# A change to a kernel

A Trainium2 kernel in raw Bass. Each change is traced through the code before it is run; then its result is given, and at the end why.

## The inputs

From the reference program:

~~~python
D_MODEL = 1024
BATCH = 1
SEQ = 512
DEPTH = 1
ROPE_THETA = 10000.0
NORM_EPS = 1e-6
Q_BLOCK = 128
DIFF_HEADS = 4
DIFF_HEAD_DIM = 64
DIFF_V_DIM = 2 * DIFF_HEAD_DIM
DIFF_WIDTH = DIFF_HEADS * DIFF_V_DIM
DIFF_QK_COLS = DIFF_HEADS * 2 * DIFF_HEAD_DIM
MLA_HEADS = 4
MLA_NOPE = 128
MLA_ROPE = 64
MLA_V = 128
MLA_Q_RANK = 384
MLA_KV_RANK = 256
MLA_WIDTH = MLA_HEADS * MLA_V
SPLIT_SIZES = (DIFF_QK_COLS, DIFF_QK_COLS, DIFF_WIDTH, DIFF_WIDTH,
               MLA_Q_RANK, MLA_KV_RANK, MLA_ROPE, MLA_WIDTH,
               D_MODEL, D_MODEL)
IN_COLS = sum(SPLIT_SIZES)
GRID_W = 64
CTX_LEN = 256
N_MIXERS = 2
N_HY_LAYERS = (DEPTH + N_MIXERS - 1) // N_MIXERS
N_ML_LAYERS = DEPTH // N_MIXERS
EPS = 1e-6
SHORT_W = 3
HY_EMB_BANDS = 16
HY_EMB_DIM = 1 + 2 * HY_EMB_BANDS
HY_FILTER_WIDTH = 64
HY_MAX_DECAY = math.log(1e-2) / 0.3
HY_MIN_DECAY = math.log(1e-2) / 1.5
ML_INNER = 2 * D_MODEL
ML_HEADS = 4
ML_HEAD_DIM = ML_INNER // ML_HEADS
ML_QKV_BLOCK = 4
def setup_inputs(seed=0):
    out = dict(first_inputs(seed))
    for name, value in second_inputs(seed + 1).items():
        if name != "x":
            out[name + "_2"] = value
    return out
def setup_inputs(seed=0):
    import zlib
    import numpy as np
    out = dict(_drawn_inputs(seed))
    spreads = {}
    factors = {'diff_lambda_q1': 8.0,
     'diff_lambda_k1': 5.835,
     'diff_lambda_q2': 200.0,
     'diff_lambda_k2': 2.683,
     'diff_subln': 4.235,
     'mla_q_norm': 8.0,
     'mla_kv_norm': 8.0,
     'mod_b_2': 3.383,
     'norm_g_2': 8.0,
     'final_g_2': 19.799,
     'hy_b_in_2': 8.0,
     'hy_sc_b_2': 8.0,
     'hy_f_b1_2': 8.0,
     'hy_f_b2_2': 7.698,
     'hy_f_b3_2': 7.082,
     'hy_freq_2': 8.0,
     'hy_b_out_2': 200.0,
     'ffn_conv_b_2': 59.027}
    for name, (base, spread) in spreads.items():
        noise = np.random.default_rng([zlib.crc32(name.encode()), seed]).standard_normal(out[name].shape)
        drawn = base * np.exp(spread * noise) if base else spread * noise
        out[name] = jnp.asarray(drawn.astype(out[name].dtype))
    for name, factor in factors.items():
        out[name] = (out[name] * factor).astype(out[name].dtype)
    return out
~~~

## The kernel

This version passes the check below. Parts that the changes do not touch are left out, as marked.

~~~python
from contextlib import ExitStack
import math
import numpy as np
import concourse.bass as bass
from concourse import mybir
F32 = mybir.dt.float32
BF16 = mybir.dt.bfloat16
F32R = mybir.dt.float32r
I32 = mybir.dt.int32
ALU = mybir.AluOpType
ACT = mybir.ActivationFunctionType
AX = mybir.AxisListType
P = 128
SEQ, D = 512, 1024
TT = SEQ // P
KD = D // P
NORM_EPS = 1e-6
HEADS = 4
HALF = 32
UNITS = 2 * HEADS
Q_RANK, KV_RANK = 384, 256
KQ, KKV = Q_RANK // P, KV_RANK // P
# ... lines 23 to 27 left out
ROWS, COLS = SEQ // 64, 64
# ... lines 29 to 42 left out
MASKED = 1e30
# ... lines 44 to 50 stand in the diff
UQ_W, UKV_W = 768, 1024
MOD_DVE = 2 * D // MOD_DVE_COLS
# ... lines 53 to 55 left out
PI_3 = float(np.float32(TWO_PI - PI_1 - PI_2))
ROUNDER = 1.5 * 2.0 ** 23
# ... lines 58 to 64 stand in the diff
    _at += _n
N_SMALL = _at
EARLY = {}
_at = 0
for _name, _n in (("pos_emb", SEQ), ("f_w1", FW), ("f_w2", FW), ("f_w3", 2 * FW)):
# ... lines 70 to 74 left out
for _name, _n in (("inv_freq", HALF), ("lam", 4 * 64)):
# ... lines 76 to 87 left out
LAT_W = (Q_RANK + KV_RANK + 2 * HALF) // 2
PIECE = SLOT // 4
NET_AFTER = (2, 4, 7)
# ... lines 91 to 98 stand in the diff
        if name not in sems:
            sems[name] = ctx.enter_context(nc.semaphore(name))
        return sems[name]
    with ctx:
# ... lines 103 to 115 left out
        def part(ap):
            pitch, n = ap.ap[0]
            first, column = divmod(ap.offset, pitch)
            a, b, twin = next(x for x in twins[ap.tensor.name] if x[0] <= column < x[1])
            return bass.AP(twin, first * (b - a) + column - a, [[b - a, n]] + [list(x) for x in ap.ap[1:]])
        x_sb = sb_twice("x_sb", [P, TT, D])
        hT = sb_twice("hT", [P, KD, SEQ])
        ring = sb_twice("ring", [P, RING, SLOT])
        mod_g = sb("mod_g", [P, 2, D])
        row = sb_twice("row", [P, D])
        small = sb("small", [P, N_SMALL])
# ... lines 127 to 134 left out
        bank = [ctx.enter_context(nc.psum_tensor(f"bank{i}", [P, 512], F32))[:, :] for i in range(8)]
        def at(kb, n, tiles=None):
            ap = arena[:, int(kb * 256):int(kb * 256) + n]
            return ap if tiles is None else ap.rearrange("p (a b) -> p a b", a=tiles)
        ident = small[:, SMALL["ident"]]
        def sm(name, i, parts=P):
            c = SMALL[name].start + i
            return small[0:parts, c:c + 1]
        qT = at(0, 2048, HEADS)
        kT = at(8, 2048, HEADS)
        dv = at(16, 2048, TT)
# ... lines 146 to 152 left out
        lat = at(54, TT * 704, TT)
# ... lines 154 to 156 left out
        roped = [at(75, 2048, TT), at(83, 2048, TT)]
        kr2 = at(83, TT * P, TT)
        qr = at(85, 1024, TT)
# ... lines 160 to 170 stand in the diff
        o_sq = at(73, 512, TT)
        o_tok = [at(107, 512, TT), at(109, 512, TT)]
        sgd = at(91, KD * SEQ, KD)
# ... lines 174 to 176 left out
        norm_row = at(48, D)
# ... lines 178 to 187 left out
        ones_sq = at(74, P)
# ... lines 189 to 217 left out
        x_low = x_sb[:].rearrange("p a (b c) -> p (a b) c", c=SEQ)
# ... lines 219 to 224 left out
        SS, RS, SS_L, RS_L, SS_H, RS_H, SS2, RS2 = 0, 4, 8, 16, 24, 32, 40, 44
        MHALF, ONE, NLAM, CSILU, RNORM, SUBLN = 64, 68, 69, 70, 78, 86
        def st(c, n=1, parts=P):
            return stat[0:parts, c:c + n]
# ... lines 229 to 241 left out
        FIRST_MGATE = len(pieces)
        pieces += [(C_MGATE, j, "fill_done", 4) for j in range(4)]
        FIRST_GATE = len(pieces)
        pieces += [(C_GD0, j, "fill_done", j + 5) for j in range(4)]
        pieces += [((C_GD1, C_GM0, C_GM1)[j // 4], j % 4, "gate_done", j + 1) for j in range(12)]
        FIRST_PD = len(pieces)
        pieces += [(C_PD + j // 4, j % 4, "merge_done", 2 * (j + 1)) for j in range(8)]
        FIRST_WO = len(pieces)
# ... lines 250 to 257 left out
        FIRST_UP = len(pieces)
# ... lines 259 to 272 left out
        def piece_parts(p):
            c, j = pieces[p][0:2]
            high = ring[:, RING - 1, (p % PIECES) * PIECE:(p % PIECES + 1) * PIECE]
            if c in BY_TOKENS or c >= C_DOWN:
                n = 2 * (LAT_W if c in (C_LAT0, C_LAT1) else 512)
                return chunk(c)[:, j * n:(j + 1) * n], high[:, 0:n]
            if c == C_UQ:
                return chunk(c)[:, j * UQ_W:(j + 1) * UQ_W], high[:, 0:UQ_W]
            if c == C_UKV:
                return (chunk(c)[:, 0:KKV * UKV_W].rearrange("p (k f) -> p k f", k=KKV)[:, :, j * 512:(j + 1) * 512],
                        high.rearrange("p (k f) -> p k f", k=KKV))
            if c in (C_PD, C_PM):
                return (chunk(c).rearrange("p (k f) -> p k f", k=HEADS)[:, :, j * 2 * P:(j + 1) * 2 * P],
                        high.rearrange("p (k f) -> p k f", k=HEADS))
            return (chunk(c).rearrange("p (k f) -> p k f", k=KD)[:, :, j * P:(j + 1) * P],
                    high.rearrange("p (k f) -> p k f", k=KD))
# ... lines 289 to 294 left out
        for c, _, name, count in pieces:
            chunk_used[c] = (name, count)
        def low_at(tag, k):
            return {"n1": 0, "n2": KD, "n3": 2 * KD}[tag] + k + 1
# ... lines 299 to 307 left out
        FILL_BANK = (7, 5, 5, 5, 5, 5, 5, 3)
# ... lines 309 to 322 left out
        def in_bank(i):
            return bank[(4, 0)[i // 4 % 2] + i % 4]
        def taps(d, n):
            return at((32, 0)[n] + 8 * d, 2048, 4)
# ... lines 327 to 334 stand in the diff
                    name, count = chunk_used[before[-1]]
# ... lines 336 to 346 stand in the diff
                if c == C_WO0:
                    sp.wait_ge(sem("merge_done"), KD)
                    sp.dma_start(fout, stream_d[C_FOUT][:, 0:2 * D]).then_inc(sem("fout_in"), 16)
            for m in range(TT):
                sp.dma_start(x_sb[:, m, :], spill_d[m * P:(m + 1) * P, :]).then_inc(sem(f"x_in{m}"), 16)
# ... lines 352 to 365 left out
        def _(pe):
            held = {}
            def take(b, name, count):
                if b in held and held[b] != (name, count):
                    pe.wait_ge(sem(held[b][0]), held[b][1])
                held[b] = (name, count)
# ... lines 372 to 375 left out
            def product3(out, lefts, rights, start=True, stop=True, terms=((0, 0), (0, 1), (1, 0))):
                passes = [(part(l[i]), part(r[j])) for i, j in terms
                          for l, r in zip(lefts, rights)]
                for n, (l, r) in enumerate(passes):
                    ins = nc.tensor.matmul(out, l, r, start=start and n == 0, stop=stop and n == len(passes) - 1)
                return ins
            def turn(b, blocks, first=0):
                for n, x in enumerate(blocks, first):
                    ins = nc.tensor.transpose(bank[b][0:x.shape[1], n * P:(n + 1) * P], x, ident)
                return ins
# ... lines 386 to 393 left out
                            pe.wait_ge(sem("piece_high"), p + i + 1)
# ... lines 395 to 402 left out
                    pe.wait_ge(sem("piece_low"), p + i + 1)
                    for k in range(KD):
                        if i == 0:
                            pe.wait_ge(sem("input_split"), low_at(tag, k))
# ... lines 407 to 411 left out
            def split_tile(p, low_input, b, name, out, count):
                pe.wait_ge(sem("piece_low"), p + 1)
                take(b, out, count)
                low, high = piece_parts(p)
                product3(bank[b], [(high[:, k, :], low[:, k, :]) for k in range(KD)],
                         [(hT[:, k, :], low_input[:, k, :]) for k in range(KD)]).then_inc(sem(name), 1)
            def tok(k, m):
                return hT[:, k, m * P:(m + 1) * P]
            def cols(c, k, a, n, width=512):
# ... lines 421 to 461 stand in the diff
                    low, high = piece_parts(p + q)
                    tokens = slice(m * P, (m + 1) * P)
# ... lines 464 to 468 left out
                    pe.wait_ge(sem("piece_low"), p + q + 1)
# ... lines 470 to 479 left out
                    pe.wait_ge(sem("piece_low"), p + n_pieces)
# ... lines 481 to 496 left out
            def turn_roped(t):
                pe.wait_ge(sem("rope_out"), 4 * t + 4)
                for h in range(HEADS):
# ... lines 500 to 505 stand in the diff
            turn_roped(1)
            def turn_latents(m):
                if m == 2:
                    pe.wait_ge(sem("kr_ready"), 1)
                    take(0, "lat_out", KQ + 1)
                    turn(0, [kr2[:, t, :] for t in range(TT)]).then_inc(sem("lat_turned"), 1)
# ... lines 512 to 519 left out
            def two_parts(piece, k, s):
                low, high = piece
                return (high[:, k, s], low[:, k, s]) if k is not None else (high[:, s], low[:, s])
            pe.wait_ge(sem("lat_low"), KQ)
            pe.wait_ge(sem("piece_low"), FIRST_UQ + KQ)
            uq = [piece_parts(FIRST_UQ + k) for k in range(KQ)]
            for m in range(TT):
                tokens = slice(m * P, (m + 1) * P)
# ... lines 528 to 535 left out
            pe.wait_ge(sem("piece_low"), FIRST_UKV + 1)
            ukv = [piece_parts(FIRST_UKV + j) for j in range(2)]
            for h in range(HEADS):
                if h == 2:
                    pe.wait_ge(sem("qr_out"), TT)
                    for b in range(2):
                        take(b, "qrT_out", b + 1)
                        turn(b, [qr[:, m, b * P:(b + 1) * P] for m in range(TT)]).then_inc(sem("qr_turned"), 1)
# ... lines 544 to 550 stand in the diff
                    pe.wait_ge(sem("qk_out"), 8)
# ... lines 552 to 584 left out
                ins.then_inc(sem("scores_done"), 1)
# ... lines 586 to 598 left out
                        pe.wait_ge(sem("piece_high"), FIRST_MGATE + q + 1)
# ... lines 600 to 603 left out
                    pe.wait_ge(sem("piece_low"), FIRST_MGATE + 4)
                    ins = product3(bank[b], lefts, rights, start=False, terms=((0, 1),))
                else:
                    pe.wait_ge(sem("piece_low"), FIRST_GATE + u - 4 + 1)
# ... lines 608 to 646 left out
                    split_tile(p, x_low, b, "gate_done", "gate_out", i + 1)
# ... lines 648 to 652 left out
                    pe.wait_ge(sem("piece_high"), p + 1)
# ... lines 654 to 656 left out
                    pe.wait_ge(sem("piece_low"), p + 1)
                    product3(bank[b], *pairs, start=False, terms=((0, 1), (1, 0))).then_inc(sem("gate_done"), 1)
            scores(0)
            pe.wait_ge(sem("piece_low"), FIRST_UKV + 2)
# ... lines 661 to 694 left out
            for i in range(2 * KD):
# ... lines 696 to 700 left out
                    pe.wait_ge(sem("piece_low"), FIRST_PD + i // 2 + 1)
                low, high = piece_parts(FIRST_PD + i // 2)
# ... lines 703 to 706 left out
            def modulation(j):
# ... lines 708 to 714 stand in the diff
# ... lines 715 to 743 left out
                            pe.wait_ge(sem("piece_high"), p + k // 2 + 1)
# ... lines 745 to 750 left out
                                pe.wait_ge(sem("piece_low"), p + k // 2 + 1)
# ... lines 752 to 804 left out
            def table(res):
                return res, (fwd_tab[:, res, :], fwd_tab[:, RES + res, :])
# ... lines 807 to 935 left out
            with nc.tensor.Fori(0, 2 * KF - first, 8) as done:
                for t in range(8):
                    i = first + t
                    pe.wait_ge(sem("piece_low"), done + (FIRST_UP + i + 1))
# ... lines 940 to 943 left out
                    low, high = piece_parts(FIRST_UP + i)
# ... lines 945 to 951 left out
        def _(act):
            def wait(name, count):
                act.wait_ge(sem(name), count)
# ... lines 955 to 962 stand in the diff
                    name, count = piece_done(p - PIECES)
                    wait(name, 2 * past + count)
                low, high = piece_parts(p)
                copy(part(high), low).then_inc(sem("piece_high"), 1)
            squares = [0]
            def square(x, c, name, i, scratch=junk):
                if squares[0]:
                    wait("squares_done", squares[0])
# ... lines 971 to 991 stand in the diff
                nc.scalar.activation(net[0][rows, :], net[1][rows, :], ACT.Sin).then_inc(sem("net_out"), 1)
                if i == 2:
                    wait("net_out", 3)
                    copy(part(h3T), net[0]).then_inc(sem("net_out"), 1)
# ... lines 996 to 1006 stand in the diff
                    ins = nc.scalar.activation(qT[:, i, :], bank[i], ACT.Identity, scale=-DIFF_SCALE)
# ... lines 1008 to 1015 stand in the diff
# ... lines 1016 to 1030 left out
            for k in range(KQ):
# ... lines 1032 to 1038 stand in the diff
                if i == KQ:
                    copy(krT, bank[0]).then_inc(sem("lat_out"), 1)
# ... lines 1041 to 1066 left out
            def exps(u, maps=(0, 1)):
                latent = u >= HEADS
                base = 32 * (u % 2)
                for a in maps[0:1] if latent else maps:
# ... lines 1071 to 1075 left out
                    for i in range(TT):
# ... lines 1077 to 1079 left out
                        nc.scalar.activation(p, bank[b][:, c:c + n], ACT.Exp, bias=sums[:, base + 4 * a + i:base + 4 * a + i + 1],
                                             scale=-1.0,
                                             accum_out=sums[:, base + 8 + 4 * a + i:base + 9 + 4 * a + i]).then_inc(sem("exp_out"), 1)
            def output_squares(u):
# ... lines 1084 to 1087 left out
                for m in range(TT):
                    ins = nc.scalar.activation(o_sq[:, m, :], o[:, m, :], ACT.Square, accum_out=st(c + m))
# ... lines 1090 to 1096 stand in the diff
                    wait("p_turned", n + 1)
                    if n >= 2:
                        wait("pv_done", n - 1)
                    copy(pT[i % 2][:, 0:(i + 1) * P], bank[5 + i % 2][:, 0:(i + 1) * P]).then_inc(sem("pT_out"), 1)
# ... lines 1101 to 1120 left out
            fill_out(0)
# ... lines 1122 to 1128 stand in the diff
                        output_squares(u)
# ... lines 1130 to 1135 left out
            act.dma_start(early, early_d).then_inc(sem("early_in"), 16)
            split_high(FIRST_GATE + 6)
            split_high(FIRST_GATE + 7)
            wait("mod_pool_done", MOD_POOL)
            for i in range(12):
# ... lines 1141 to 1153 stand in the diff
            act.dma_start(bias_row, rows_d[3:4, :]).then_inc(sem("filter_rows_in"), 16)
            wait("gate_done", 12)
            for m in range(TT):
                act.dma_start(x_sb[:, m, :], x_d[m * P:(m + 1) * P, :]).then_inc(sem(f"x_in{m}"), 16)
# ... lines 1158 to 1385 left out
        def _(pool):
            steps = [0]
            def wait(name, count):
                pool.wait_ge(sem(name), count)
            def link(ins):
                steps[0] += 1
                ins.then_inc(sem("pool_step"), 1)
                pool.wait_ge(sem("pool_step"), steps[0])
# ... lines 1394 to 1399 left out
            def rsqrt_sum(dst, src, left, name):
                link(nc.gpsimd.tensor_scalar(st(dst), st(src), 1.0 / D, st(left), ALU.mult, ALU.add))
                nc.gpsimd.tensor_tensor(st(dst), st(dst), st(MHALF), ALU.pow).then_inc(sem(name), 1)
            link(nc.gpsimd.memset(st(MHALF, 4), -0.5))
            nc.gpsimd.memset(st(ONE), 1.0).then_inc(sem("one_ready"), 1)
# ... lines 1405 to 1423 stand in the diff
                rsqrt(RS_L + 4, SS_L + 4, 4, KV_RANK, "roots")
# ... lines 1425 to 1427 left out
            def subtract(low, high):
                return nc.gpsimd.tensor_tensor(part(low), low, part(high), ALU.subtract)
            def split_low(p, past=0):
                wait("piece_high", past + (p + 1))
                subtract(*piece_parts(p)).then_inc(sem("piece_low"), 1)
# ... lines 1433 to 1438 stand in the diff
                w = modw_pool[j % 2]
                wait(f"modw_in{j % 2}", 16 * (j // 2 + 1))
# ... lines 1441 to 1455 left out
                    wait("probs_ready", 4)
# ... lines 1457 to 1470 stand in the diff
            def z_product(c):
# ... lines 1472 to 1559 left out
        def _(dve):
            steps = [0]
            V = nc.vector
            def wait(name, count):
                dve.wait_ge(sem(name), count)
            def link(ins):
                steps[0] += 1
                ins.then_inc(sem("dve_step"), 1)
                dve.wait_ge(sem("dve_step"), steps[0])
            def split_low(p):
                wait("piece_high", p + 1)
                low, high = piece_parts(p)
                V.tensor_tensor(part(low), low, part(high), ALU.subtract).then_inc(sem("piece_low"), 1)
            def wrap(r, a, k, quarter):
# ... lines 1574 to 1578 left out
                link(V.scalar_tensor_tensor(out=r, in0=k, scalar=-PI_3, in1=r, op0=ALU.mult, op1=ALU.add))
# ... lines 1580 to 1596 stand in the diff
            for m in range(TT):
                ins = V.tensor_scalar(ang[:, m * HALF:(m + 1) * HALF], rowed[:, ROWED["inv_freq"]], posf[:, m:m + 1], None, ALU.mult)
            link(ins)
            for i, t in enumerate((sin_t, cos_t)):
                wrap(t, ang, rope_tmp[:, 0:128], i).then_inc(sem("angle_ready"), 1)
# ... lines 1602 to 1607 stand in the diff
            V.tensor_reduce(sums[:, 62:64], prod, AX.X, ALU.add).then_inc(sem("lambda_sums"), 1)
            def net_layer(i):
# ... lines 1610 to 1617 left out
# ... lines 1618 to 1626 stand in the diff
                        link(ins)
                ins.then_inc(sem("mod_dve_done"), 1)
# ... lines 1629 to 1641 stand in the diff
                return V.tensor_tensor(out[:, 0:n - past], src[:, past:n], rope_tmp[:, past:n], ALU.add)
            def rope_key():
# ... lines 1644 to 1647 left out
                src, out = by_pair(lat[:, :, 640:704]), by_pair(kr2[:, :, 0:64])
                t4 = rope_tmp[:, 0:TT * 64].rearrange("p (m two c) -> p m two c", m=TT, two=2)
                V.tensor_tensor(t4[:, :, 0:1], src[:, :, 1:2], angles(nsin_t), ALU.mult)
                link(V.tensor_tensor(t4[:, :, 1:2], src[:, :, 0:1], angles(sin_t), ALU.mult))
# ... lines 1652 to 1667 stand in the diff
            rope_key().then_inc(sem("kr_ready"), 1)
            wait("roots", TT + 2)
# ... lines 1670 to 1675 left out
            for i in range(KQ + KKV):
                high, low, norm = (cqT, cq_low, sm("q_norm", i)) if i < KQ else (ckvT, ckv_low, sm("kv_norm", i - KQ))
# ... lines 1678 to 1732 left out
            def gate_output(u):
                h, o = u % HEADS, o_tok[u % 2]
                wait("o_read", u + 1)
                if u < HEADS:
                    wait("roots", TT + 2 + u + 1)
                    r = st(RS_H + 4 * (u % 2), 4).unsqueeze(2).broadcast_to([P, TT, P])
                    link(V.tensor_tensor(o, o, r, ALU.mult))
# ... lines 1740 to 1746 stand in the diff
                high, low = ((qn, dv) if u >= HEADS else (qT, kT))
                high, low = high[:, u % HEADS, :], low[:, u % HEADS, :]
                wait("oT_out", u + 1)
                V.tensor_tensor(part(low), low, part(high), ALU.subtract).then_inc(sem("oT_low"), 1)
# ... lines 1751 to 1768 left out
            split_output(UNITS - 4)
# ... lines 1770 to 1789 stand in the diff
# ... lines 1790 to 1906 left out
                    V.tensor_tensor(part(x[:, k, :]), x[:, k, :], part(hT[:, k, :]), ALU.subtract).then_inc(sem("input_split"), 1)
            def step(ins):
                steps[0] += 1
                ins.then_inc(sem("dve_step"), 1)
                return steps[0]
            def after(n):
                dve.wait_ge(sem("dve_step"), n)
# ... lines 1914 to 2142 left out
    return np.concatenate([np.arange(res, SEQ, RES) for res in range(RES)])
# ... lines 2144 to 2160 left out
    return np.concatenate([fwd, inv, minus], axis=1).astype(np.float32)
def _by_feature(v, n):
    return v.reshape(n, P).T
def kernel(**inputs):
# ... lines 2165 to 2219 left out
    small = np.zeros((P, N_SMALL), f32)
# ... lines 2221 to 2244 left out
    masks[:, 0, :] = np.eye(P)
# ... lines 2246 to 2252 stand in the diff
    }
    arrays = {k: np.ascontiguousarray(v) for k, v in arrays.items()}
    nc = _bacc.Bacc("TRN2", target_bir_lowering=False, num_devices=1)
# ... lines 2256 to 2263 stand in the diff
~~~

## The check

Each version is built for the chip and then run in the instruction-level simulator with its race detector on. The run must end, and the outputs must be finite and agree with the reference within bounds. A version can fail by a data race, a semaphore race, a deadlock, NaN or inf, wrong values, a read of memory that it has not written, or a refusal by the build. The simulator fills memory that was never written with NaN and refuses most reads of bytes that still belong to an earlier tile.

## Change 1, to the kernel above

~~~diff
--- before.py
+++ after.py
@@ -44,7 +44,9 @@
 MOD_POOL_COLS = 128
 MOD_POOL = 4 * D // MOD_POOL_COLS
 MOD_DVE_COLS = 256
-MOD_AFTER = (9, 11, 13, 15, 16, 17, 18, 19)
+MOD_EARLY = 3
+MOD_AFTER = (10, 12, 15, 17, 19)
+SGD_AFTER = 13
 ROOTS_AFTER = (11, 21, 23, 25, 27)
 PAUSE_AFTER = 17
 GATE_PIECES = ((), (), (0,), (1,), (2,), (3,), (4, 5), ())
@@ -58,7 +60,7 @@
 PI_BELOW = float(np.nextafter(np.float32(math.pi), np.float32(0)))
 SMALL = {}
 _at = 0
-for _name, _n in (("ident", P), ("norm_in", KD), ("norm_g1", KD), ("norm_g2", KD), ("q_norm", KQ), ("kv_norm", KKV),
+for _name, _n in (("norm_in", KD), ("ident", P), ("norm_g1", KD), ("norm_g2", KD), ("q_norm", KQ), ("kv_norm", KKV),
                   ("hy_b_in", 24), ("hy_sc_w", 72), ("hy_sc_b", 24), ("conv_w", 9 * KF), ("conv_b", KF),
                   ("cond", KD), ("mod_b", 4 * KD), ("minus_t", TT), ("f_b", 3), ("freq", 1), ("subln", 1)):
     SMALL[_name] = slice(_at, _at + _n)
@@ -91,8 +93,8 @@
 PIECES = 4
 def slot_of(c):
     return RING - 1 if c == C_FOUT else (c if c < C_FOUT else c - 1) % (RING - 1)
-def build_program(nc, x_d, pos_d, stream_d, mod_d, mod_b_d, small_d, early_d, rowed_d, masks_d,
-                  tables_d, deltas_d, rows_d, spill_d, norm_row_d, mod_spill_d, out_d):
+def build_program(nc, x_d, xT_d, pos_d, stream_d, mod_d, mod_b_d, small_d, early_d, rowed_d, masks_d,
+                  tables_d, deltas_d, rows_d, spill_d, norm_row_d, mod_spill_d, rs_row_d, out_d):
     ctx = ExitStack()
     sems = {}
     def sem(name):
@@ -160,11 +162,14 @@
         dgate = at(75, 2048, TT)
         mgate = at(83, 2048, TT)
         modw_dve = [at(65, 2048, KD), at(75, 2048, KD)]
+        modw_early = [at(24 + 8 * j, 2048, KD) for j in range(MOD_EARLY)]
         modw_pool = [at(99, 1024, KD), at(103, 1024, KD)]
-        x1_norm = at(75, TT * D, TT)
+        x_tok = at(75, TT * D, TT)
+        rs_row = at(48, SEQ)
         mod_back = at(75, 4 * D)
         rowed = at(107, N_ROWED)
         cos_t, sin_t, nsin_t = (at(109 + 0.5 * i, 128) for i in range(3))
+        cos_rs, sin_rs, nsin_rs = (at(66 + 0.5 * i, 128) for i in range(3))
         probs1 = [at(54, 1280), at(59, 1280)]
         probs2 = at(64, 1280)
         pT = [at(69, 512), at(71, 512)]
@@ -327,8 +332,6 @@
         block = ctx.enter_context(nc.Block())
         @block.sync
         def _(sp):
-            for m in range(TT):
-                sp.dma_start(x_sb[:, m, :], x_d[m * P:(m + 1) * P, :]).then_inc(sem(f"x_in{m}"), 16)
             def load_chunk(c):
                 before = [b for b in range(c) if slot_of(b) == slot_of(c)]
                 if before:
@@ -336,11 +339,20 @@
                     sp.wait_ge(sem(name), count)
                 n = {C_UQ: KQ * UQ_W, C_UKV: KKV * UKV_W}.get(c, SLOT)
                 sp.dma_start(chunk(c)[:, 0:n], stream_d[c][:, 0:n]).then_inc(sem(f"chunk_landed{slot_of(c)}"), 16)
-            for p in range(PIECES):
+            for k in range(2):
+                sp.dma_start(x_low[:, k, :], xT_d[:, k * SEQ:(k + 1) * SEQ]).then_inc(sem(f"half_landed{k}"), 16)
+                sp.dma_start(piece_parts(0)[0][:, k * 512:(k + 1) * 512],
+                             stream_d[C_DQ][:, k * 512:(k + 1) * 512]).then_inc(sem(f"half_landed{k}"), 16)
+            for p in range(1, PIECES):
+                sp.dma_start(x_low[:, 2 * p:2 * p + 2, :],
+                             xT_d[:, 2 * p * SEQ:(2 * p + 2) * SEQ].rearrange("p (k t) -> p k t", k=2)).then_inc(sem(f"first_landed{p}"), 16)
                 sp.dma_start(piece_parts(p)[0], stream_d[C_DQ][:, p * PIECE:(p + 1) * PIECE]).then_inc(sem(f"first_landed{p}"), 16)
+            sp.dma_start(small[:, KD:], small_d[:, KD:]).then_inc(sem("constants_in"), 16)
             sp.dma_start(rowed, rowed_d).then_inc(sem("constants_in"), 16)
             sp.dma_start(pos_sb[:], pos_d).then_inc(sem("constants_in"), 16)
             sp.dma_start(masks[:], masks_d.rearrange("p (a b) -> p a b", a=2)).then_inc(sem("constants_in"), 16)
+            for m in range(TT):
+                sp.dma_start(x_tok[:, m, :], x_d[m * P:(m + 1) * P, :]).then_inc(sem(f"x_in{m}"), 16)
             for c in range(C_DK, C_HYO + 2):
                 if c != C_FOUT:
                     load_chunk(c)
@@ -421,41 +433,36 @@
                 return chunk(c)[:, k * width + a:k * width + a + n]
             def keep_running(b, n=512):
                 nc.tensor.matmul(bank[b][:, 0:n], ident, small[:, 0:n], start=True, stop=True)
-            pe.wait_ge(sem("small_in"), 16)
-            for _ in range(3):
-                keep_running(7)
-            for m in range(TT):
-                if m == 2:
-                    keep_running(7)
-                pe.wait_ge(sem("n1_scaled"), m + 1)
-                for k in range(4):
-                    if m == 0:
-                        take(k, "input_split", low_at("n1", k))
-                    ins = nc.tensor.transpose(bank[k][:, m * P:(m + 1) * P], x1_norm[:, m, k * P:(k + 1) * P], ident)
-                    if m == TT - 1:
-                        ins.then_inc(sem("n1_turned"), 1)
+            pe.wait_ge(sem("dve_step"), 1)
+            for n in (512, 512, 256):
+                nc.tensor.matmul(bank[7][:, 0:n], row[:, 0:P], row[:, 0:n], start=True, stop=True)
             def first_chunk():
-                for k in range(KD):
-                    pe.wait_ge(sem("n1_high"), k + 1)
-                    if k % 2 == 0:
-                        pe.wait_ge(sem("piece_high"), k // 2 + 1)
-                    high = piece_parts(k // 2)[1][:, k % 2 * 512:k % 2 * 512 + 512]
+                for q in range(PIECES):
+                    low, high = piece_parts(q)
+                    for i in range(2):
+                        k = 2 * q + i
+                        pe.wait_ge(sem("n1_high"), k + 1)
+                        if k == 0:
+                            pe.wait_ge(sem("half_high"), 1)
+                        else:
+                            pe.wait_ge(sem("piece_high"), q + 1)
+                        for m in range(TT):
+                            if k == 0:
+                                take(4 + m, "rope_out", m + 1)
+                            product3(bank[4 + m], [(tok(k, m),)], [(high[:, i * 512:(i + 1) * 512],)],
+                                     start=k == 0, stop=False, terms=((0, 0),))
+                    for i in range(2):
+                        k = 2 * q + i
+                        pe.wait_ge(sem("input_split"), low_at("n1", k))
+                        for m in range(TT):
+                            tokens = slice(m * P, (m + 1) * P)
+                            product3(bank[4 + m], [(None, x_low[:, k, tokens])], [(high[:, i * 512:(i + 1) * 512], None)],
+                                     start=False, stop=False, terms=((1, 0),))
+                    pe.wait_ge(sem("piece_low"), q + 1)
                     for m in range(TT):
-                        if k == 0:
-                            take(4 + m, "rope_out", m + 1)
-                        product3(bank[4 + m], [(tok(k, m),)], [(high,)], start=k == 0, stop=False, terms=((0, 0),))
-                    if k + 4 < KD:
-                        take(k, "input_split", low_at("n1", k + 4))
-                        turn(k, [x1_norm[:, m, (k + 4) * P:(k + 5) * P] for m in range(TT)]).then_inc(sem("n1_turned"), 1)
-                for q in range(PIECES):
-                    pe.wait_ge(sem("piece_low"), q + 1)
-                    pe.wait_ge(sem("input_split"), low_at("n1", 2 * q + 1))
-                    low, high = piece_parts(q)
-                    for m in range(TT):
-                        tokens = slice(m * P, (m + 1) * P)
-                        product3(bank[4 + m], [(hT[:, 2 * q + i, tokens], x_low[:, 2 * q + i, tokens]) for i in range(2)],
-                                 [(high[:, i * 512:(i + 1) * 512], low[:, i * 512:(i + 1) * 512]) for i in range(2)],
-                                 start=False, stop=q == PIECES - 1, terms=((0, 1), (1, 0))).then_inc(sem("in_done"), 1)
+                        product3(bank[4 + m], [(tok(2 * q + i, m), None) for i in range(2)],
+                                 [(None, low[:, i * 512:(i + 1) * 512]) for i in range(2)],
+                                 start=False, stop=q == PIECES - 1, terms=((0, 1),)).then_inc(sem("in_done"), 1)
             def project_tokens(p, n_pieces, width, b0, name, held_by, inputs, high_part, low_part, by_tile=0,
                                between=None, last_between=None):
                 def piece_product(q, m):
@@ -500,6 +507,7 @@
                     i = 4 * t + h
                     take(i % 4, "qk_out", i + 1)
                     turn(i % 4, [roped[t][:, m, h * P:(h + 1) * P] for m in range(TT)]).then_inc(sem("qk_turned"), 1)
+            pe.wait_ge(sem("constants_in"), 64)
             turn_roped(0)
             input_chunk(3, LAT_W)
             input_chunk(4, LAT_W)
@@ -544,7 +552,7 @@
                 take(4 + h, "latk_out", h + 1)
                 product3(bank[4 + h], [two_parts(ukv[0], k, slice(h * P, (h + 1) * P)) for k in range(KKV)],
                          [(ckvT[:, k, :], ckv_low[:, k, :]) for k in range(KKV)]).then_inc(sem("latk_done"), 1)
-            pe.wait_ge(sem("constants_in"), 48)
+            pe.wait_ge(sem("constants_in"), 64)
             def scores(u):
                 latent, h = u >= HEADS, u % HEADS
                 if u == 0:
@@ -708,7 +716,7 @@
                 if j == 0:
                     pe.wait_ge(sem("mod_back_in"), 16)
                     pe.wait_ge(sem("mod_dve_done"), MOD_DVE)
-                    pe.wait_ge(sem("ones_ready"), 1)
+                    pe.wait_ge(sem("one_ready"), 2)
                     take(3, "modc_read", 1)
                 for c in range(j * KD, (j + 1) * KD):
                     ins = nc.tensor.matmul(bank[3][:, c:c + 1], mod_sum(c), st(ONE), start=True, stop=True)
@@ -955,8 +963,15 @@
             def copy(out, in_):
                 return nc.scalar.activation(out, in_, ACT.Copy)
             def split_high(p, past=0):
+                if p == 0:
+                    for k in range(2):
+                        wait(f"half_landed{k}", 32)
+                        s = slice(k * 512, (k + 1) * 512)
+                        low, high = piece_parts(p)
+                        copy(part(high[:, s]), low[:, s]).then_inc(sem("piece_high" if k else "half_high"), 1)
+                    return
                 if p < PIECES:
-                    wait(f"first_landed{p}", 16)
+                    wait(f"first_landed{p}", 32)
                 else:
                     chunk_landed(act, pieces[p][0], 4 * past)
                 if p >= PIECES:
@@ -971,21 +986,19 @@
                 squares[0] += 1
                 assert squares[0] == squares_at(name, i)
                 nc.scalar.activation(scratch[:, 0:x.shape[1]], x, ACT.Square, accum_out=st(c)).then_inc(sem("squares_done"), 1)
-            act.dma_start(small[:], small_d).then_inc(sem("small_in"), 16)
+            act.dma_start(small[:, 0:KD], small_d[:, 0:KD]).then_inc(sem("gain_in"), 16)
+            for p in range(PIECES):
+                split_high(p)
             for m in range(TT):
                 wait(f"x_in{m}", 16)
-                square(x_sb[:, m, :], SS + m, "n1", m)
-            split_high(0)
-            split_high(1)
-            for k in range(KD):
-                wait("n1_turned", k + 1)
-                nc.scalar.activation(part(hT[:, k, :]), bank[k % 4], ACT.Identity, scale=sm("norm_in", k)).then_inc(sem("n1_high"), 1)
-                if k in (1, 3):
-                    split_high(2 + k // 2)
+                square(x_tok[:, m, :], SS + m, "n1", m)
+            wait("constants_in", 64)
             nc.scalar.activation(st(CSILU, KD), small[:, SMALL["cond"]], ACT.Silu).then_inc(sem("cond_ready"), 1)
             for i, t in enumerate((sin_t, cos_t)):
                 wait("angle_ready", i + 1)
                 nc.scalar.activation(t, t, ACT.Sin).then_inc(sem("rope_table"), 1)
+                if i == 0:
+                    split_high(4)
             def net_out(i):
                 wait("net_angle", i + 1)
                 rows = slice(0, FW if i < 2 else P)
@@ -996,11 +1009,9 @@
             def input_out(i):
                 wait("in_done", in_done_at(i))
                 m = i % 4
-                if i < 12:
-                    copy(dv[:, m, :], in_bank(i)).then_inc(sem("in_out"), 1)
-                else:
-                    c = LAT_W * (i // 4 - 3)
-                    copy(lat[:, m, c:c + LAT_W], in_bank(i)[:, 0:LAT_W]).then_inc(sem("in_out"), 1)
+                c = LAT_W * (i // 4 - 3)
+                dst, src = (dv[:, m, :], in_bank(i)) if i < 12 else (lat[:, m, c:c + LAT_W], in_bank(i)[:, 0:LAT_W])
+                nc.scalar.activation(dst, src, ACT.Identity, scale=st(RS + m)).then_inc(sem("in_out"), 1)
             def qk_out(i):
                 wait("qk_turned", i + 1)
                 if i < 4:
@@ -1008,8 +1019,9 @@
                 else:
                     ins = copy(kT[:, i - 4, :], bank[i - 4])
                 ins.then_inc(sem("qk_out"), 1)
-            for p in range(4, 15):
+            for p in range(5, 15):
                 split_high(p)
+            wait("roots", TT)
             for i in range(8, 12):
                 input_out(i)
             for i in range(4):
@@ -1032,7 +1044,7 @@
                 split_high(FIRST_UQ + k)
             def dgate_out(m):
                 wait("dgate_done", tile_done(4, m))
-                nc.scalar.activation(dgate[:, m, :], bank[4 + m], ACT.Silu).then_inc(sem("dgate_out"), 1)
+                nc.scalar.activation(dgate[:, m, :], bank[4 + m], ACT.Silu, scale=st(RS + m)).then_inc(sem("dgate_out"), 1)
             dgate_out(0)
             dgate_out(1)
             for i in range(KQ + KKV):
@@ -1090,7 +1102,11 @@
                 ins.then_inc(sem("o_ss"), 1)
             def fill_out(u):
                 wait("fill_done", u + 1)
-                copy(mgate[:, u, :] if u < 4 else sgd[:, u - 4, :], bank[FILL_BANK[u]]).then_inc(sem("fill_out"), 1)
+                if u < TT:
+                    ins = nc.scalar.activation(mgate[:, u, :], bank[FILL_BANK[u]], ACT.Identity, scale=st(RS + u))
+                else:
+                    ins = copy(sgd[:, u - 4, :], bank[FILL_BANK[u]])
+                ins.then_inc(sem("fill_out"), 1)
             def probs_out(u):
                 for i in range(TT):
                     n = 4 * u + i
@@ -1122,7 +1138,7 @@
             for u in range(UNITS):
                 probs_out(u)
                 if u == HEADS:
-                    nc.scalar.activation(mgate, mgate, ACT.Silu).then_inc(sem("mgate_ready"), 1)
+                    nc.scalar.activation(mgate, mgate, ACT.Silu).then_inc(sem("gates_ready"), 1)
                 if u + 1 < UNITS:
                     exps(u + 1)
                     if u < HEADS:
@@ -1141,13 +1157,14 @@
                 if i - 2 in NET_AFTER:
                     net_out(NET_AFTER.index(i - 2))
                 split_high(FIRST_GATE + 8 + i)
-                wait("gate_done", i + 1)
+                wait("gate_scaled", i + 1 + (i >= 6))
                 dst = sgd[:, 4 + i, :] if i < 4 else sgm[:, i - 4, :]
                 nc.scalar.activation(dst, bank[i % 4], ACT.Sigmoid).then_inc(sem("gate_out"), 1)
                 if i in (1, 2):
                     output_out(UNITS - 3 + i)
-                if i == 2:
-                    nc.scalar.activation(sgd[:, 0:4, :], sgd[:, 0:4, :], ACT.Sigmoid).then_inc(sem("sgd_ready"), 1)
+                if i == 6:
+                    wait("gate_scaled", 7)
+                    nc.scalar.activation(sgd[:, 0:4, :], sgd[:, 0:4, :], ACT.Sigmoid).then_inc(sem("gates_ready"), 1)
             act.dma_start(norm_row, rows_d[0:1, :].partition_broadcast(P).rearrange("p a d -> p (a d)")).then_inc(sem("norm_row_in"), 16)
             wait("o_ready", UNITS)
             wait("mod_spilled", 16 * MOD_POOL // 2)
@@ -1405,19 +1422,28 @@
             for m in range(TT):
                 wait("squares_done", squares_at("n1", m))
                 rsqrt(RS + m, SS + m, 1, D, "roots")
+            wait("roots", TT)
+            pool.dma_start(rs_row_d.rearrange("a (m p) -> p (a m)", p=P), st(RS, TT),
+                           allow_slow_non_contiguous=True).then_inc(sem("rs_row_moved"), 16)
+            link(nc.gpsimd.memset(mod_g[:], 0.0))
+            pool.dma_start(mod_g[0:1, :, :].rearrange("p a b -> p (a b)"), mod_b_d).then_inc(sem("mod_b_in"), 16)
             C = MOD_POOL_COLS
             def load_pool(j):
                 pool.dma_start(modw_pool[j % 2], mod_d[:, j * 1024:(j + 1) * 1024].rearrange("p (k c) -> p k c", k=KD)).then_inc(sem(f"modw_in{j % 2}"), 16)
-            def load_dve(j):
-                if j == 0:
+            def dve_weights(j):
+                a = MOD_POOL * 1024 + j * 2048
+                return mod_d[:, a:a + 2048].rearrange("p (k c) -> p k c", k=KD)
+            def load_early(j):
+                pool.dma_start(modw_early[j], dve_weights(j)).then_inc(sem("mod_b_in"), 16)
+            def load_dve(i):
+                if i == 0:
                     wait("pT_out", 4 * UNITS)
                     wait("pv_done", 4 * UNITS)
-                elif j == 1:
+                elif i == 1:
                     wait("o_ready", UNITS)
                 else:
-                    wait("mod_dve_done", j - 1)
-                a = MOD_POOL * 1024 + j * 2048
-                pool.dma_start(modw_dve[j % 2], mod_d[:, a:a + 2048].rearrange("p (k c) -> p k c", k=KD)).then_inc(sem(f"modw_in{j % 2}"), 16)
+                    wait("mod_dve_done", MOD_EARLY + i - 1)
+                pool.dma_start(modw_dve[i % 2], dve_weights(MOD_EARLY + i)).then_inc(sem(f"modw_in{i % 2}"), 16)
             def latent_roots():
                 wait("squares_done", squares_at("lat", 7))
                 rsqrt(RS_L, SS_L, 4, Q_RANK, "roots")
@@ -1433,6 +1459,8 @@
             wait("lambda_sums", 1)
             load_pool(0)
             load_pool(1)
+            for j in range(MOD_EARLY):
+                load_early(j)
             wait("cond_ready", 1)
             cb = st(CSILU, KD).unsqueeze(2).broadcast_to([P, KD, C])
             for j in range(MOD_POOL):
@@ -1457,14 +1485,15 @@
                 for h in range(HEADS):
                     if j == ROOTS_AFTER[1 + h]:
                         head_roots(h)
-            link(nc.gpsimd.memset(mod_g[:], 0.0))
-            pool.dma_start(mod_g[0:1, :, :].rearrange("p a b -> p (a b)"), mod_b_d).then_inc(sem("mod_b_in"), 16)
+            wait("rs_row_moved", 16)
+            wait("scores_done", UNITS)
+            pool.dma_start(rs_row, rs_row_d.partition_broadcast(P).rearrange("p a d -> p (a d)")).then_inc(sem("rs_row_moved"), 16)
             load_dve(0)
             load_dve(1)
             wait("o_turned", UNITS)
-            nc.gpsimd.memset(ones_sq, 1.0).then_inc(sem("ones_ready"), 1)
-            for j in range(2, MOD_DVE):
-                load_dve(j)
+            nc.gpsimd.memset(ones_sq, 1.0).then_inc(sem("one_ready"), 1)
+            for i in range(2, MOD_DVE - MOD_EARLY):
+                load_dve(i)
             def hid_low_out(j):
                 wait("hid_high", j + 1)
                 subtract(hid[:, j, :], hid_high(j)).then_inc(sem("hid_low"), 1)
@@ -1580,17 +1609,18 @@
                 if quarter:
                     link(V.tensor_scalar(r, r, math.pi / 2, None, ALU.add))
                 return V.tensor_scalar(r, r, PI_BELOW, -PI_BELOW, ALU.min, ALU.max)
-            for m in range(TT):
-                wait("roots", m + 1)
-                V.tensor_scalar(x1_norm[:, m, :], x_sb[:, m, :], st(RS + m), None, ALU.mult).then_inc(sem("n1_scaled"), 1)
-            split_low(0)
-            for k in range(KD):
-                wait("n1_high", k + 1)
-                V.scalar_tensor_tensor(out=part(x_low[:, k, :]), in0=bank[k % 4], scalar=sm("norm_in", k), in1=part(hT[:, k, :]),
-                                       op0=ALU.mult, op1=ALU.subtract).then_inc(sem("input_split"), 1)
-            for p in range(1, PIECES):
+            link(V.memset(row[:, 0:SEQ], 1.0))
+            wait("gain_in", 16)
+            for p in range(PIECES):
+                for k in (2 * p, 2 * p + 1):
+                    wait(f"first_landed{p}" if p else f"half_landed{k}", 32)
+                    V.tensor_scalar(part(hT[:, k, :]), x_low[:, k, :], sm("norm_in", k), None, ALU.mult).then_inc(sem("n1_high"), 1)
+                for k in (2 * p, 2 * p + 1):
+                    wait("n1_high", k + 1)
+                    V.scalar_tensor_tensor(out=part(x_low[:, k, :]), in0=x_low[:, k, :], scalar=sm("norm_in", k),
+                                           in1=part(hT[:, k, :]), op0=ALU.mult, op1=ALU.subtract).then_inc(sem("input_split"), 1)
                 split_low(p)
-            wait("constants_in", 48)
+            wait("constants_in", 64)
             ang = nsin_t
             posf = sums[:, 0:TT]
             link(V.tensor_copy(posf, pos_sb[:]))
@@ -1602,6 +1632,9 @@
             wait("rope_table", 1)
             wait("angle_ready", 2)
             link(V.tensor_scalar(nsin_t, sin_t, -1.0, None, ALU.mult))
+            def by_root(out, t):
+                rs = st(RS, TT).unsqueeze(2).broadcast_to([P, TT, HALF])
+                return V.tensor_tensor(out.rearrange("p (m c) -> p m c", m=TT), t.rearrange("p (m c) -> p m c", m=TT), rs, ALU.mult)
             lam = rowed[:, ROWED["lam"]].rearrange("p (a b c) -> p a b c", a=2, b=2)
             prod = rope_tmp[:, 0:128].rearrange("p (a c) -> p a c", a=2)
             link(V.tensor_tensor(prod, lam[:, :, 0, :], lam[:, :, 1, :], ALU.mult))
@@ -1618,9 +1651,14 @@
                 wrap(r, a, k, 0).then_inc(sem("net_angle"), 1)
             def mod_chunk(j):
                 C = MOD_DVE_COLS
-                wait(f"modw_in{j % 2}", 16 * (MOD_POOL // 2 + j // 2 + 1))
+                if j < MOD_EARLY:
+                    w = modw_early[j]
+                    wait("mod_b_in", 16 * (1 + MOD_EARLY))
+                else:
+                    i = j - MOD_EARLY
+                    w = modw_dve[i % 2]
+                    wait(f"modw_in{i % 2}", 16 * (MOD_POOL // 2 + i // 2 + 1))
                 acc = mod_g[:].rearrange("p a b -> p (a b)")[:, j * C:(j + 1) * C]
-                w = modw_dve[j % 2]
                 for k in range(KD):
                     ins = V.scalar_tensor_tensor(out=acc, in0=w[:, k, :], scalar=st(CSILU + k), in1=acc, op0=ALU.mult, op1=ALU.add)
                     if k < KD - 1:
@@ -1629,13 +1667,14 @@
             def table(t, m, groups, halves):
                 v = t[:, m * HALF:(m + 1) * HALF]
                 return v.unsqueeze(1).broadcast_to([P, groups * halves, HALF])
-            def rope_tile(out, src, m, groups, past=0):
+            def rope_tile(out, src, m, groups, past=0, tables=(nsin_t, sin_t, cos_t)):
+                nsin, sin, cos = tables
                 o3 = src.rearrange("p (g c) -> p g c", c=HALF)
                 t3 = rope_tmp[:, 0:groups * 64].rearrange("p (g two c) -> p two g c", two=2, c=HALF)
                 s4 = src.rearrange("p (g two c) -> p two g c", two=2, c=HALF)
-                V.tensor_tensor(t3[:, 0], s4[:, 1], table(nsin_t, m, groups, 1), ALU.mult)
-                link(V.tensor_tensor(t3[:, 1], s4[:, 0], table(sin_t, m, groups, 1), ALU.mult))
-                link(V.tensor_tensor(o3, o3, table(cos_t, m, groups, 2), ALU.mult))
+                V.tensor_tensor(t3[:, 0], s4[:, 1], table(nsin, m, groups, 1), ALU.mult)
+                link(V.tensor_tensor(t3[:, 1], s4[:, 0], table(sin, m, groups, 1), ALU.mult))
+                link(V.tensor_tensor(o3, o3, table(cos, m, groups, 2), ALU.mult))
                 n = groups * 64
                 if past:
                     V.tensor_tensor(out[:, n - past:n], src[:, 0:past], rope_tmp[:, 0:past], ALU.add)
@@ -1652,16 +1691,28 @@
                 link(V.tensor_tensor(out, src, angles(cos_t).broadcast_to([P, TT, 2, HALF]), ALU.mult))
                 link(V.tensor_tensor(out, out, t4, ALU.add))
                 return V.tensor_copy(kr2[:, :, 64:128], kr2[:, :, 0:64])
+            split_low(4)
+            wait("roots", TT)
+            by_root(nsin_rs, nsin_t)
+            by_root(sin_rs, sin_t)
             wait("rope_table", 2)
-            for p in range(4, 8):
+            link(by_root(cos_rs, cos_t))
+            for p in range(5, 8):
                 split_low(p)
             for i in range(8):
                 wait("in_done", in_done_at(i))
                 wait("rope_out", i) if i else wait("lambda_sums", 1)
-                rope_tile(roped[i // 4][:, i % 4, :], in_bank(i), i % 4, 8).then_inc(sem("rope_out"), 1)
+                rope_tile(roped[i // 4][:, i % 4, :], in_bank(i), i % 4, 8,
+                          tables=(nsin_rs, sin_rs, cos_rs)).then_inc(sem("rope_out"), 1)
+                if i == 4:
+                    wait("cond_ready", 1)
+                    mod_chunk(0)
                 split_low(8 + i)
+            mod_chunk(1)
             for p in range(16, 24):
                 split_low(p)
+                if p == 19:
+                    mod_chunk(2)
             wait("rope_out", 8)
             wait("in_out", 12)
             wait("qk_turned", 8)
@@ -1740,7 +1791,7 @@
                     wait("dgate_out", TT)
                     g = dgate
                 else:
-                    wait("mgate_ready", 1)
+                    wait("gates_ready", 1)
                     g = mgate
                 V.tensor_tensor(o, o, g[:, :, h * P:(h + 1) * P], ALU.mult).then_inc(sem("o_ready"), 1)
             def split_output(u):
@@ -1770,20 +1821,30 @@
             output(UNITS - 1)
             gate_output(UNITS - 1)
             split_output(UNITS - 3)
-            wait("mod_b_in", 16)
-            wait("cond_ready", 1)
+            def scale_gate(i):
+                wait("gate_done", i + 1)
+                V.tensor_tensor(bank[i % 4], bank[i % 4], rs_row, ALU.mult).then_inc(sem("gate_scaled"), 1)
             for p in range(FIRST_GATE + 6, FIRST_PD + 4):
+                if p == FIRST_GATE + 8:
+                    wait("rs_row_moved", 32)
+                if p >= FIRST_GATE + 8:
+                    scale_gate(p - FIRST_GATE - 8)
                 split_low(p)
-                if p in (FIRST_GATE + 8, FIRST_GATE + 9):
-                    split_output(p - FIRST_GATE + UNITS - 10)
+                if p - FIRST_GATE == SGD_AFTER:
+                    wait("fill_out", UNITS)
+                    first_four = sgd[:, 0:4, :]
+                    V.tensor_tensor(first_four, first_four, rs_row.unsqueeze(1).broadcast_to([P, 4, SEQ]),
+                                    ALU.mult).then_inc(sem("gate_scaled"), 1)
+                if p in (FIRST_GATE + 9, FIRST_GATE + 10):
+                    split_output(p - FIRST_GATE + UNITS - 11)
                 if p - FIRST_GATE - 7 in NET_AFTER:
                     net_layer(NET_AFTER.index(p - FIRST_GATE - 7))
                 if p - FIRST_GATE in MOD_AFTER:
-                    mod_chunk(MOD_AFTER.index(p - FIRST_GATE))
+                    mod_chunk(MOD_EARLY + MOD_AFTER.index(p - FIRST_GATE))
             wait("net_out", 4)
             V.tensor_tensor(part(h3T[FW:P, :]), net[0][FW:P, :], part(h3T[FW:P, :]), ALU.subtract).then_inc(sem("h3_ready"), 1)
             wait("gate_out", 12)
-            wait("sgd_ready", 1)
+            wait("gates_ready", 2)
             for d in range(KD):
                 wait("merge_done", d + 1)
                 V.tensor_tensor(sgd[:, d, :], sgd[:, d, :], bank[d], ALU.mult).then_inc(sem("merge_out"), 1)
@@ -2246,7 +2307,7 @@
     masks[:, 1, :] = np.where(np.arange(P)[None, :] > np.arange(P)[:, None], MASKED, 0.0)
     rows = np.stack([a["norm_final"], a["hy_b_out_2"][0], a["final_g_2"], a["hy_bias_2"][0]])
     arrays = {
-        "x_in": a["x"][0], "pos_in": np.ascontiguousarray(a["positions"][0].reshape(TT, P).T.astype(np.int32)),
+        "x_in": a["x"][0], "xT_in": a["x"][0].T.reshape(KD, P, SEQ).transpose(1, 0, 2).reshape(P, KD * SEQ), "pos_in": np.ascontiguousarray(a["positions"][0].reshape(TT, P).T.astype(np.int32)),
         "weights_in": stream, "mod_w_in": mod, "mod_b_in": a["mod_b_2"][:, by_use[4 * D:]], "small_in": small, "early_in": early,
         "rowed_in": rowed, "masks_in": masks.reshape(P, 2 * P).astype(ml_dtypes.bfloat16),
         "tables_in": _transform_tables(), "deltas_in": deltas, "rows_in": rows,
@@ -2256,8 +2317,9 @@
     args = [nc.dram_tensor(k, v.shape, mybir.dt.from_np(v.dtype), kind="ExternalInput").ap() for k, v in arrays.items()]
     out = nc.dram_tensor("y_out", (SEQ, D), F32, kind="ExternalOutput").ap()
     spill = nc.dram_tensor("x_spill", (SEQ, D), F32, kind="Internal").ap()
+    rs_row = nc.dram_tensor("rs_row", (1, SEQ), F32, kind="Internal").ap()
     mod_spill = nc.dram_tensor("mod_spill", (P, 4 * D), F32, kind="Internal").ap()
     norm_row = nc.dram_tensor("norm_row", (1, D), F32, kind="Internal").ap()
-    build_program(nc, *args, spill, norm_row, mod_spill, out)
+    build_program(nc, *args, spill, norm_row, mod_spill, rs_row, out)
     r = _run(nc, [arrays], core_ids=[0])
     return r.results[0]["y_out"].reshape(1, SEQ, D)
~~~

### Trace

1. Hunks, in order.
- Constants: `MOD_EARLY = 3`, five-entry `MOD_AFTER`, `SGD_AFTER = 13`. `norm_in` moves to the head of SMALL.
- Signature gains `xT_d` and `rs_row_d`.
- Views: `modw_early` at 24/32/40, `x_tok` 75-91, `rs_row` 48-50, `cos_rs/sin_rs/nsin_rs` 66-67.5.
- SP: x transposed into `x_low`, paired with pieces; `half_landed`, `first_landed`; `small[:, KD:]`; `constants_in` reaches 64.
- PE: transposes gone, `first_chunk` rewritten, `row` dummies, new constants waits, `one_ready` 2.
- ACT: piece 0 in halves, squares on `x_tok`, RS as scale, `gates_ready`, `gate_scaled`.
- Pool: RS row through DRAM, early `mod_g`, early weight loads.
- DVE: gain and split of x, scaled rope tables, `scale_gate`, early `mod_chunk`.
- Host: `xT_in`, `rs_row`.

2. Algebra. RMS scaling is per token, so leaving it out of hT requires it on every consumer. Does one miss it? DQ and DK get it through `by_root` tables (rope is linear). DV and both latents get `scale=st(RS + m)` in `input_out`; the rope key is cut from `lat`, already scaled. The diff gate gets it in `dgate_out`, mgate in `fill_out` for u < 4 (token tiles). The first four feature gates get it through `sgd[:, 0:4]` times `rs_row`, the twelve others through `scale_gate`. All are covered before any nonlinearity.

3. First loads. `half_landed{k}` gets two DMAs of 16, and its waits are for the full 32; likewise `first_landed{p}`. No partial count is used, as the Trainium skill's DMA page demands. `x_low` k holds columns k*512..+512 of `xT_d`, and the host's reshape (KD,P,SEQ), transpose (1,0,2) gives feature k*128+p at partition p. The gain is waited by `gain_in` 16, one DMA. `small[:, KD:]` is covered by 64 in `constants_in`, four DMAs of 16. The printed waits on DVE, ACT and PE all say 64.

4. DVE split, p=0: waits `half_landed0` 32, writes `part(hT[:,0])`, `n1_high` 1; k=1 gives 2. Then `wait("n1_high", k + 1)` guards the read of hT, and `x_low` is overwritten in place by x*g - high, `input_split` 1, 2. `split_low(0)` waits `piece_high` 1, which ACT raises only on the second half; ACT is strict FIFO, so the first half precedes it. p=3 ends with `n1_high` 8, `piece_low` 4. Closed.

5. PE `first_chunk`. k=0 waits `half_high` 1, k=1 `piece_high` 1. `terms=((0,0),)` uses tok and high; `((1,0),)` takes `l[1]=x_low`, `r[0]=high`; `((0,1),)` takes tok and low. The None entries are never picked. start is only at k=0, stop at q=3. in_done rises 4 per q, 16 in total as before. High of piece q is last read before those increments, so a slot reuse keyed to them remains safe. The dummy writes bank 7 from `row` columns 0-511, set by the memset at `dve_step` 1; bank 7 is then started afresh on the same queue.

6. Does another writer touch `row` while the dummy reads it? `square` writes `junk`, whose definition is left out. If it aliased `row` there would be a race; nothing printed says so. Likewise, uses of `keep_running` (it reads `ident`) between first chunk and the new constants wait fall in left-out lines, as would any residual wait on `small_in`.

7. Circular wait among ACT, DVE and PE at the start? ACT does pieces 0-3, squares, constants, Silu, then `angle_ready` 1, Sin, `split_high(4)`. DVE reaches the angles after `split_low(3)`, needing only ACT's first four pieces. Both angle increments precede `wait("rope_table", 1)`. `split_low(4)` needs `piece_high` 5, from ACT after the first Sin; that needs piece 0's use, which PE reaches with DVE's earlier work. Then `roots` 4: Pool follows ACT's squares. No cycle.

8. Overlap of `x_tok` (75-91) with `roped` (75-91): DVE writes roped after `wait("roots", TT)`, which follows the squares that read x_tok. Closed. The scaled tables at 66-67.5 sit above `lat` (54-65). Lines 154-156, where `rope_tmp` may lie, are left out. Their three writes end in `link(by_root(cos_rs...))`, whose step wait covers the two earlier ones because DVE completes in order.

9. Early modulation. Pool memsets mod_g with a link, then the bias DMA (16) and three weight DMAs on `mod_b_in`; DVE waits 16*(1+3)=64, the full sum. `cond_ready` is waited at i == 4. Chunks 0, 1, 2 run before `rope_key` and the latent work in DVE order, so later latent tiles that reuse 24-48 and depend on DVE's latent normalisation follow. Late chunks 3-7 map to i=0..4; load i=2 waits `mod_dve_done` 4, i.e. chunk 3 on slot 0. Parity counts 16*(16 + i//2 + 1) match 32 pool loads. Five entries of MOD_AFTER complete MOD_DVE = 8.

10. `rs_row`. Pool waits `roots` 4, stores RS as token m*128+p, waits `rs_row_moved` 16 before reading back, and DVE waits 32. The overwrite of 48-50 is guarded by `scores_done` UNITS; what lives there before is left out, though a score operand would fit. The later `norm_row` DMA at 48-52 follows ACT's wait at i=11 for `gate_scaled` 13, which is all twelve scalings plus the sgd one. Closed.

11. `gate_scaled` counts. p-FIRST_GATE runs 6..19, so i = p-8 is 0..11. Scale 5 at 13 gives 6, then the sgd product gives 7, scale 6 gives 8. ACT waits i+1 below 6 and i+2 from 6: i=5 waits 6, i=6 waits 8, i=11 waits 13. The sigmoid on sgd[0:4] at i=6 waits 7. The `scale_gate` operands are one PSUM and one SBUF input with a 4-byte PSUM output, legal on VectorE. It follows `gate_done`, ACT reads after it, and PE retakes the bank on `gate_out`.

12. Deadlock in that loop? DVE's scale i needs gate i, which needs piece_low up to FIRST_GATE+4+i, already done. ACT's iteration i splits piece FIRST_GATE+8+i first, and DVE's scale i stands before split_low of that piece. `split_output(6)` moves to p=9: it needs `oT_out` from ACT i=1, after `gate_scaled` 2, which DVE raised just before at p=9. At the old place p=8 it would have blocked; the move is the needed one. Net: layer 1 at 11 needs ACT i=4, whose predecessor i=3 needs scale 3, raised at 11 before it. Layer 2 at 14 needs ACT i=6, whose `net_out` precedes its gate wait and whose i=5 needs 6, raised at 13. Progress holds.

13. Merged semaphores: `gates_ready` 1 is mgate and 2 is sgd, both from ACT in order; `one_ready` 1 and 2 both come from Pool. Of the visible names seven are added and six dropped, so one more semaphore; the total cannot be formed.

14. Weighing: the riskiest new access is the in-place PSUM scaling with `rs_row`, closed by `wait("gate_scaled", i + 1 + (i >= 6))` and `wait("rs_row_moved", 32)`. Residual risk lies in unseen aliases (junk, rope_tmp, region 48) and stale names. No printed line yields a fault; the forecast is a pass.

Verdict before the run: it passes the check (chance of passing: 77 in 100).

### Result

The version passed the check. It also gave the right result on a Trainium2 chip.

## Why change 1 passed

A near version deadlocked:

~~~text
DeadlockException: Deadlock detected!
simulate(): machine quiescent with 29 timeline(s) still parked — deadlock:
  core 0 I-1824: parked on SemWait { wait: SyncWait { sync_type: semaphore, id: 160, ant_name: Some("oT_out"), wait_mode: sem_ge_imm, wait_value: Some(7), wait_reg: None }, receive_overhead_ns: 29 }
  core 0 I-5450: parked on SemWait { wait: SyncWait { sync_type: semaphore, id: 225, ant_name: Some("gate_scaled"), wait_mode: sem_ge_imm, wait_value: Some(2), wait_reg: None }, receive_overhead_ns: 8 }
[cut]
~~~

From that version to this one:

~~~diff
--- before.py
+++ after.py
@@ -1836,6 +1836,6 @@
                     V.tensor_tensor(first_four, first_four, rs_row.unsqueeze(1).broadcast_to([P, 4, SEQ]),
                                     ALU.mult).then_inc(sem("gate_scaled"), 1)
-                if p in (FIRST_GATE + 8, FIRST_GATE + 9):
-                    split_output(p - FIRST_GATE + UNITS - 10)
+                if p in (FIRST_GATE + 9, FIRST_GATE + 10):
+                    split_output(p - FIRST_GATE + UNITS - 11)
                 if p - FIRST_GATE - 7 in NET_AFTER:
                     net_layer(NET_AFTER.index(p - FIRST_GATE - 7))
~~~

The tightest place is the loop on VectorE that now scales each gate before ScalarE may read it. ScalarE, in gate pass i, waits `wait("gate_scaled", i + 1 + (i >= 6))` and only then, for i in (1, 2), runs `output_out(UNITS - 3 + i)`, the likely source of `oT_out` 7 and 8 (its body is left out). VectorE's `split_output(u)` waits `wait("oT_out", u + 1)`.

In the near version `split_output(6)` stood at `p == FIRST_GATE + 8`. There VectorE had run only `scale_gate(0)`, so `gate_scaled` was 1, and it waited for `oT_out` 7. ScalarE at i = 1 waited for `gate_scaled` 2, which `scale_gate(1)` raises one trip later on VectorE. The message shows a wait on each of the two semaphores: I-1824 on `oT_out` 7 and I-5450 on `gate_scaled` 2; it names no engines.

The line `if p in (FIRST_GATE + 9, FIRST_GATE + 10):` puts `split_output(6)` after `scale_gate(1)` and `split_output(7)` after `scale_gate(2)`, so the `gate_scaled` increment that each wait depends on, through ScalarE, comes earlier in VectorE's own order. The rule, from the code and the message: a wait on an in-order engine must not depend on an increment that this engine issues later.

The trace in hindsight. The forecast was right. Step 12 decided it: it paired `split_output(6)` with ScalarE's i = 1 and `gate_scaled` 2, and said that the old place at p=8 would have blocked, as the near run shows.

Step 13 is false in "seven are added and six dropped, so one more semaphore". The printed lines drop seven, `first_landed0` among them because its loop becomes `for p in range(1, PIECES)`; the visible net change is zero.

Steps 6, 8, 9 and 10 rested partly on left-out lines: the aliases of `junk` and `rope_tmp`, the users of 24-48 and of region 48, and any leftover wait on `small_in`. The passing run settles them for the simulator; the chip run shows only a right result there.

To carry over. When a change makes one in-order engine wait on a new semaphore raised inside another engine's loop, list that other engine's own waits in the same trips, and check that each new increment precedes any wait that depends on it.
